# A change to a kernel

A Trainium2 kernel in raw Bass. Each change is traced through the code before it is run; then its result is given, and at the end why.

## The inputs

From the reference program:

~~~python
D_MODEL = 2048
BATCH = 1
SEQ = 512
DEPTH = 2
DEC_BATCH = 8
DEC_SEQ = 8
PAST_LEN = 1024
PAGE_SIZE = 128
N_A_LAYERS = DEPTH // 2
N_B_LAYERS = DEPTH - N_A_LAYERS
D_CONV = D_MODEL
CONV_WIDTH = 3
N_HEADS = 16
Q_LORA_RANK = 512
KV_LORA_RANK = 512
QK_NOPE_DIM = 128
QK_ROPE_DIM = 64
V_HEAD_DIM = 128
D_ATTN = N_HEADS * V_HEAD_DIM
SOFTMAX_SCALE = (QK_NOPE_DIM + QK_ROPE_DIM) ** -0.5
ROPE_THETA = 10000.0
RMS_EPS = 1e-6
Q_BLOCK = 128
kernel_name = "yoco_shortconv_mla_step"
_drawn_inputs = setup_inputs
def setup_inputs(seed: int = 0) -> dict:
    key = jax.random.key(seed)
    ks = jax.random.split(key, 26)
    f32 = jnp.float32
    n_pages = PAST_LEN // PAGE_SIZE
    n_used = DEC_BATCH * n_pages
    n_pool = n_used + max(1, n_used // 4)
    nrm = lambda k, shape, s: jax.random.normal(k, shape, f32) * s
    page_table = jax.random.permutation(ks[0], n_pool)[:n_used].reshape(DEC_BATCH, n_pages).astype(jnp.int32)
    return {
        'x_prompt': nrm(ks[1], (BATCH, SEQ, D_MODEL), 1.0),
        'x_sample': nrm(ks[2], (DEC_BATCH, DEC_SEQ, D_MODEL), 1.0),
        'state_conv': nrm(ks[3], (N_A_LAYERS, DEC_BATCH, CONV_WIDTH - 1, D_CONV), 1.0),
        'cache_ckv': nrm(ks[4], (n_pool, PAGE_SIZE, KV_LORA_RANK), 1.0),
        'cache_kpe': nrm(ks[5], (n_pool, PAGE_SIZE, QK_ROPE_DIM), 1.0),
        'page_table': page_table,
        'c_prompt': nrm(ks[6], (BATCH, D_MODEL), 1.0),
        'c_sample': nrm(ks[7], (DEC_BATCH, D_MODEL), 1.0),
        'w_ada': nrm(ks[8], (DEPTH, D_MODEL, 3 * D_MODEL), 0.5 * D_MODEL ** -0.5),
        'b_ada': nrm(ks[9], (DEPTH, 3 * D_MODEL), 0.02),
        'g_pre': 1.0 + nrm(ks[10], (DEPTH, D_MODEL), 0.02),
        'g_post': 1.0 + nrm(ks[11], (DEPTH, D_MODEL), 0.02),
        'conv_w_in': nrm(ks[12], (N_A_LAYERS, D_MODEL, 4 * D_CONV), D_MODEL ** -0.5),
        'conv_w': nrm(ks[13], (N_A_LAYERS, CONV_WIDTH, D_CONV), CONV_WIDTH ** -0.5),
        'conv_w_out': nrm(ks[14], (N_A_LAYERS, D_CONV, D_MODEL), D_CONV ** -0.5),
        'kv_g_in': 1.0 + nrm(ks[15], (D_MODEL,), 0.02),
        'kv_w_down': nrm(ks[16], (D_MODEL, KV_LORA_RANK + QK_ROPE_DIM), D_MODEL ** -0.5),
        'kv_g_latent': 1.0 + nrm(ks[17], (KV_LORA_RANK,), 0.02),
        'kv_w_up': nrm(ks[18], (KV_LORA_RANK, N_HEADS, QK_NOPE_DIM + V_HEAD_DIM), KV_LORA_RANK ** -0.5),
        'mla_w_in': nrm(ks[19], (N_B_LAYERS, D_MODEL, Q_LORA_RANK + D_ATTN), D_MODEL ** -0.5),
        'mla_g_q': 1.0 + nrm(ks[20], (N_B_LAYERS, Q_LORA_RANK), 0.02),
        'mla_w_uq': nrm(ks[21], (N_B_LAYERS, Q_LORA_RANK, N_HEADS * (QK_NOPE_DIM + QK_ROPE_DIM)), Q_LORA_RANK ** -0.5),
        'mla_w_out': nrm(ks[22], (N_B_LAYERS, D_ATTN, D_MODEL), D_ATTN ** -0.5),
    }
def setup_inputs(seed=0):
    import zlib
    import numpy as np
    out = dict(_drawn_inputs(seed))
    spreads = {}
    factors = {'g_post': 7.071, 'kv_g_in': 2.749, 'kv_g_latent': 2.977, 'mla_g_q': 8.0}
    for name, (base, spread) in spreads.items():
        noise = np.random.default_rng([zlib.crc32(name.encode()), seed]).standard_normal(out[name].shape)
        drawn = base * np.exp(spread * noise) if base else spread * noise
        out[name] = __import__('jax').numpy.asarray(drawn.astype(out[name].dtype))
    for name, factor in factors.items():
        out[name] = (out[name] * factor).astype(out[name].dtype)
    return out
~~~

## The kernel

This version passes the check below. Parts that the changes do not touch are left out, as marked.

~~~python
from contextlib import ExitStack
import numpy as np
import concourse.bass as bass
from concourse import mybir
F32 = mybir.dt.float32
F32R = mybir.dt.float32r
I32 = mybir.dt.int32
ALU = mybir.AluOpType
ACT = mybir.ActivationFunctionType
AX = mybir.AxisListType
P = 128
D = 2048
KT = D // P
TP = 512
NB, NS = 8, 8
TS = NB * NS
T = TP + TS
HALF = T // 2
H = 16
R = 512
CT = R // P
NOPE, ROPE, VD = 128, 64, 128
# ... lines 23 to 30 left out
G = 4
QT = TP // P
SO_BEGUN = G
CH = 1024
CH3 = 2 * 3 * P
CH2 = 2 * 2 * P
HK = KT // 2
PROD = 7
# ... lines 39 to 49 left out
PAIRS = KT // 2
W_PAIR = W_PLAIN + 4
W_KV = W_PAIR + PROD * (PAIRS - 1)
# ... lines 53 to 61 left out
W_GRP = W_MLA + 2 * (CT + H) + H // G
W_OUT = W_GRP + 6 * (H // G)
W_PAIR2 = W_OUT + 4
# ... lines 65 to 78 left out
class Chunk:
    def __init__(self, c, k=0, i=None):
        self.c, self.k, self.i = c, k, i
    def __add__(self, d):
        return Chunk(self.c + d, self.k, self.i)
    def at(self, d=0):
        return self.c + d if self.i is None else self.i * self.k + (self.c + d)
    @property
    def slot(self):
        return self.c % 2
    def turns(self):
        first = self.c // 2 + 1 if self.c < W_PRE else (self.c - W_KV) // 2 + (RAW_TURNS + 1)
        return first if self.i is None else self.i * (self.k // 2) + first
    def src(self):
        return self.at() if self.c < W_PRE else self.at(S_KV - W_KV)
def build(nc, wstream, adastream, x_in, small_in, cos_in, sin_in, pages, ptab, wk_in, wv_in,
          y_out, cst_out, ckv_out, kpe_out, rope_park, y_park):
    with ExitStack() as ctx:
# ... lines 97 to 100 left out
        def at(name, off, shape, dt=F32):
            n = int(np.prod(shape[1:]))
            assert off + n <= arena_floats, (name, off + n)
            return nc.alloc_sbuf_tensor_at(name, shape, dt, offset=base + 4 * off)
# ... lines 105 to 111 left out
        xo = place(KT * T)
# ... lines 113 to 125 left out
        B1 = at("tiles", bo, [P, KT * T])
        TH = at("t_hi", bo, [P, 4, HK, HALF], F32R)
        ADA_FIRST = at("ada_first_ring", bo + KT * T - 4 * CH, [P, 4, CH])
        TH2, TL2 = at("t_hi_out", xo, [P, 4, HK, HALF], F32R), at("t_lo_out", bo, [P, KT, 2, HALF], F32R)
        BH, BL = (at(f"b12_{n}", xo + i * HK * HALF, [P, HK, HALF], F32R) for i, n in enumerate(("hi", "lo")))
        WR = at("w_raw", place(2 * CH), [P, 2, CH])
        WH = at("w_hi", place(2 * CH), [P, 2, CH], F32R)
        WL = at("w_lo", place(2 * CH), [P, 2, CH], F32R)
        po = place(2 * KT * T)
        OH = at("operand_hi", po, [P, KT * T], F32R)
        OL = at("operand_lo", po + KT * T, [P, KT * T], F32R)
        CKH = at("latent_hi", po, [P, CT * TP], F32R)
        CKL = at("latent_lo", po + 2048, [P, CT * TP], F32R)
        QPE = at("q_rope_split", po + 4096, [P, G * TP], F32R)
# ... lines 140 to 147 stand in the diff
        NAT = at("page_latent", po + 5760, [P, NPG, R])
# ... lines 149 to 161 stand in the diff
        mo = place(96 * NM)
        MOD = at("mod", mo, [P, 96, NM])
        so = place(SMALL)
# ... lines 165 to 170 left out
        RC = at("rstd_columns", place(16), [P, 16])
        PTB = at("page_ids", place(NB * NPG), [1, NB * NPG], I32)
        ro = place(T)
        R0 = at("rstd0", ro, [P, T])
        uo = place(TP + 8 + NB * (NS + 2))
# ... lines 176 to 207 left out
        PS = ctx.enter_context(nc.psum_tensor("ps", [P, 8, 512], F32))
# ... lines 209 to 211 left out
        ident = small("ident")
# ... lines 213 to 216 left out
        def halves(ap):
            return ap.rearrange("p (a n) -> p a n", a=2)
# ... lines 219 to 239 left out
        def part_block(t, kh, a, lo=0, n=HK):
            return t[:, :].rearrange("p (k a n) -> p k a n", a=2, n=HALF)[:, HK * kh + lo:HK * kh + lo + n, a, :]
# ... lines 242 to 246 left out
        w_hi_ready, w_lo_ready, w_used = sem("w_hi_ready"), sem("w_lo_ready"), sem("w_used")
# ... lines 248 to 253 left out
        t_raw, t_hi, t_lo, pre_copied = (sem(n) for n in ("t_raw", "t_hi", "t_lo", "pre_copied"))
# ... lines 255 to 258 left out
        cols_made, col_roots, col_rstd = sem("cols_made"), sem("col_roots"), sem("col_rstd")
        rstd_out = sem("rstd_out")
# ... lines 261 to 263 left out
        y_hi, y_ready, gain_ready = sem("y_hi"), sem("y_ready"), sem("gain_ready")
# ... lines 265 to 289 left out
        str_done, spt_v, spt_a, spv_done, ols_ready, olt_done, olt_evac = (
            sem(n) for n in ("str_done", "spt_v", "spt_a", "spv_done", "ols_ready", "olt_done", "olt_evac"))
        wv_landed = [sem(f"wv_landed{i}") for i in range(G)]
        so_done, so_evac = sem("so_done"), sem("so_evac")
        o_hi, o_ready = sem("o_hi"), sem("o_ready")
        wo = {k: [sem(f"wo_{k}{i}") for i in range(2)] for k in ("sq", "sq_used", "evac", "scaled")}
        normed, out_normed, yout_ready, y_added = sem("normed"), sem("out_normed"), sem("yout_ready"), sem("y_added")
# ... lines 297 to 300 left out
        def _(sp):
# ... lines 302 to 439 left out
            sp.wait_ge(w_used, pair_operand(0, PAIRS - 1, 4).at(1))
            sp.wait_ge(y_parked, pairs_parked(0, PAIRS - 1))
# ... lines 442 to 444 left out
            sp.wait_ge(w_used, pair_operand(0, PAIRS - 1, 6).at(1))
# ... lines 446 to 449 left out
            sp.wait_ge(y_parked, pairs_parked(0, PAIRS))
# ... lines 451 to 474 left out
            sp.dma_start(kpe_out, KPE[0:ROPE, :]).then_inc(stored, 16)
            for n in range(W_REST + 5, W_GRP + 2):
                load_w(Chunk(n))
            def load_wk(h, s):
                sp.dma_start(WK[s][:, :], wk_in[bass.ds(h, 1), :, :].rearrange("a p n -> p (a n)")).then_inc(wk_landed[s], 16)
# ... lines 480 to 500 left out
            def group_loads(g, n, last):
                for k in range(6):
                    load_w(n + k)
                if last:
                    sp.wait_ge(tables_landed, 48)
                    sp.wait_ge(w_used, W_OUT)
# ... lines 507 to 525 left out
            def load_wv(h, s):
                sp.dma_start(WV[:, s, :], wv_in[bass.ds(h, 1), :, :].rearrange("a p n -> p (a n)")).then_inc(wv_landed[s], 16)
            sp.wait_ge(new_done, NB)
# ... lines 529 to 534 left out
            sp.wait_ge(olt_evac, NB + BEGUN)
# ... lines 536 to 540 left out
            sp.wait_ge(w_lo_ready, W_OUT + 3)
            load_pair(1, 1, 1, RA12, raw_landed[1])
            sp.wait_ge(w_lo_ready, W_OUT + 4)
# ... lines 544 to 546 left out
            sp.wait_ge(y_parked, pairs_parked(1, PAIRS - 2))
            sp.dma_start(YA[:, :], y_park[:, 8 * T:11 * T]).then_inc(x_landed[2], 16)
            sp.dma_start(YM[:, :], y_park[:, 11 * T:12 * T]).then_inc(x_landed[2], 16)
            for g, idx in enumerate((1, 2)):
                sp.wait_ge(w_used, pair_operand(1, PAIRS - 1, idx).at(1))
                sp.dma_start(X1_ODD[:, 4 * g:4 * g + 4, :], tile_pairs(y_out)[:, 4 * g:4 * g + 4, 1, :]).then_inc(x_landed[g], 16)
            sp.wait_ge(w_used, pair_operand(1, PAIRS - 1, 4).at(1))
# ... lines 554 to 563 left out
        def _(pool):
            def rest(n, width=CH):
                pool.wait_ge(w_hi_ready, n.at(1))
                pool.tensor_tensor(WL[:, n.slot, 0:width], WR[:, n.slot, 0:width], WH[:, n.slot, 0:width].bitcast(F32),
                                   ALU.subtract).then_inc(w_lo_ready, 1)
# ... lines 569 to 579 stand in the diff
                c = slice(2 * n * T, (2 * n + 1) * T)
                pool.wait_ge(out_normed, 2 * n + 1)
                pool.dma_start(y_out[:, c], B1[:, c], accum_op=ALU.add).then_inc(y_added, 16)
        @block.tensor
        def _(pe):
            def tile(n, p, ready=None, each=None, hi=OH, lo=OL, kts=KT, cols=P, split=2):
                per = kts // split
                last = None
                for q in range(split):
# ... lines 589 to 601 left out
                    pe.wait_ge(w_lo_ready, c.at(1))
# ... lines 603 to 609 left out
            def three_tiles(n, i, ready, each=None):
                for w in (WH, WL):
                    pe.wait_ge(w_hi_ready if w is WH else w_lo_ready, n.at(1))
# ... lines 613 to 636 left out
            def two_tiles(n, i):
                for w in (WH, WL):
                    pe.wait_ge(w_hi_ready if w is WH else w_lo_ready, n.at(1))
# ... lines 640 to 652 left out
            def product(c, hi, lo, bank, first, last):
# ... lines 654 to 658 left out
                pe.wait_ge(w_lo_ready, c.at(1))
# ... lines 660 to 719 left out
            def column_rstd(added, n, use):
                for s in added:
                    pe.wait_ge(s, n + BEGUN)
                for b, o in enumerate(TOKENS):
                    last = pe.matmul(PS[:, 6, b:b + 1], ACC[:, o:o + P], small("ones", 0, 1), start=True, stop=True)
                last.then_inc(cols_made, 1)
# ... lines 726 to 732 stand in the diff
                for a in range(2):
                    last = pe.matmul(PS[:, 6 + a, 0:HALF], small("ones"), TT[k % 2][:, a * HALF:(a + 1) * HALF],
                                     start=(k == 0), stop=(k == n - 1), skip_group_check=True)
# ... lines 736 to 758 left out
            def plain_part(c, banks, blocks, first, split, ready):
                pe.wait_ge(w_hi_ready, c.at(1))
                for (hi, lo), bank, halves_ready in zip(blocks, banks, ready):
                    for k in range(HK):
                        if k % (HK // 2) == 0:
                            pe.wait_ge(split, halves_ready[k // (HK // 2)])
# ... lines 765 to 767 left out
                pe.wait_ge(w_lo_ready, c.at(1))
                for (hi, lo), bank in zip(blocks, banks):
                    for k in range(HK):
                        last = pe.matmul(PS[:, bank, 0:HALF], WL[:, c.slot, k * P:(k + 1) * P], hi(k),
                                         start=False, stop=(not first and k == HK - 1), skip_group_check=True)
                last.then_inc(w_used, 1)
# ... lines 774 to 782 stand in the diff
            plain_pair(Chunk(W_PLAIN), y_ready)
            def mixed_out(kind, kh, a):
                return [lambda k: TH2[:, kind, k, :], lambda k: TL2[:, k + HK * kh, a, :]]
            U_1, U_2, U_3, U_4 = mixed_out(0, 0, 0), mixed_out(1, 1, 1), mixed_out(2, 0, 1), mixed_out(3, 1, 0)
# ... lines 787 to 821 left out
            pe.wait_ge(part_evac, evacuated(UNITS - 2 + PAIRS, "c21"))
# ... lines 823 to 831 left out
            pe.wait_ge(w_lo_ready, n.at(1))
# ... lines 833 to 855 left out
            def rope_tiles(g, n):
# ... lines 857 to 859 left out
                for w in (WH, WL):
                    if w is WL:
                        pe.wait_ge(w_lo_ready, n.at(1))
# ... lines 863 to 881 left out
            with pe.Fori(0, H // G) as g:
                n = Chunk(W_GRP, 6, g)
                def key_tiles(nn, c):
                    pe.wait_ge(w_hi_ready, nn.at(1))
                    for w in (WH, WL):
                        if w is WL:
                            pe.wait_ge(w_lo_ready, nn.at(1))
# ... lines 889 to 895 left out
                def value_tiles(nn, c):
                    pe.wait_ge(w_hi_ready, nn.at(1))
                    for w in (WH, WL):
                        if w is WL:
                            pe.wait_ge(w_lo_ready, nn.at(1))
# ... lines 901 to 909 left out
                def query_tiles(nn, c):
                    pe.wait_ge(w_hi_ready, nn.at(1))
                    for w in (WH, WL):
                        if w is WL:
                            pe.wait_ge(w_lo_ready, nn.at(1))
# ... lines 915 to 1015 left out
            def sample_turn(b):
# ... lines 1017 to 1022 left out
                pe.transpose(PS[0:NS, 6, 0:P], PRS[:, PAST:PAST + NS], ident).then_inc(str_done, 1)
# ... lines 1024 to 1034 left out
            def sample_out_turn(b, new):
# ... lines 1036 to 1039 left out
                last.then_inc(olt_done, 1)
# ... lines 1041 to 1050 left out
            sample_values(NB - 1, last=True)
            pe.wait_ge(olt_evac, NB - 1 + BEGUN)
            sample_out_turn(NB - 1, NB)
            pe.wait_ge(olt_evac, NB + BEGUN)
            with pe.Fori(0, H // G) as i:
                for s in range(G):
                    pe.wait_ge(wv_landed[s], i * 16 + 16)
                    pe.wait_ge(so_evac, i * G + (s + 1 - G + SO_BEGUN))
                    for k in range(CT):
                        last = pe.matmul(PS[:, 4 + s, 0:P].rearrange("p (b t) -> p b t", b=NB), WV[:, s, k * VD:(k + 1) * VD],
# ... lines 1061 to 1067 stand in the diff
        @block.scalar
        def _(act):
            def round_w(n, width=CH):
# ... lines 1071 to 1073 left out
                act.activation(WH[:, n.slot, 0:width], WR[:, n.slot, 0:width], ACT.Copy).then_inc(w_hi_ready, 1)
            def column_root(use):
                act.wait_ge(cols_made, 2 * use - 1)
                act.activation(RC[:, 0:6], PS[:, 6, 0:6], ACT.Sqrt, bias=RC[:, 6:7], scale=1.0 / D).then_inc(col_roots, 1)
            def root(k, reg):
                act.wait_ge(var_ready, k)
                r = RS[(reg - 1) % 2]
                act.activation(r[:, :], r[:, :], ACT.Sqrt).then_inc(root_ready, 1)
# ... lines 1082 to 1092 left out
            def split_high(kh, a, h, done):
                lo = h * (HK // 2)
                dst = part_block(OH, kh, a, lo, HK // 2) if (kh, a) != (0, 1) else BH[:, lo:lo + HK // 2, :]
                act.activation(dst, part_block(B1, kh, a, lo, HK // 2), ACT.Copy).then_inc(done, 1)
# ... lines 1097 to 1103 left out
            def round_plain(i):
# ... lines 1105 to 1107 left out
                act.activation(WH[:, c.slot, :], WR[:, i % 2, :], ACT.Copy).then_inc(w_hi_ready, 1)
            def blocks(kh, a, lo=0, n=HK):
                return X[:, :].rearrange("p (k a n) -> p k a n", a=2, n=HALF)[:, HK * kh + lo:HK * kh + lo + n, a, :]
            def mixed_hi(kind, kh, a, raw, lo=0, n=HK):
                act.wait_ge(t_raw, raw)
# ... lines 1113 to 1184 left out
            def mixed_out(kind, kh, a, raw):
                act.wait_ge(t_raw, raw)
                act.activation(TH2[:, kind, :, :], part_block(B1, kh, a), ACT.Copy).then_inc(t_hi, 1)
# ... lines 1188 to 1197 left out
            def pair_square(y, q, j, a):
                n = pair_unit(y, q)[0]
                if q == 0:
                    act.wait_ge(w_used, (W_PLAIN, W_OUT)[y] + 3 + j)
# ... lines 1202 to 1208 left out
            def pair_scale(y, q, j):
                v = pair_unit(y, q)[1]
                src, dst = pair_sources(y, q)[j], ((C11, C12), (C21, C22))[j]
                n = TP - HALF
                if q == 0:
                    act.wait_ge(gain_ready, y + 1)
                    act.wait_ge(u_done, KT)
                elif q >= 2:
                    act.wait_ge(y_parked, pairs_parked(y, q - 1))
                act.wait_ge((co, wo)[y]["sq"][j], q + 1 + (q == PAIRS - 1 and j))
                gain = AT[:, 2 * q + j, 0:1]
                last = act.activation(dst[1][v][:, 0:n], src[1][:, 0:n], ACT.Copy, scale=gain)
                if q == 0:
                    last = act.activation(dst[1][v][:, n:HALF], src[1][:, n:HALF], ACT.Copy)
                last = act.activation(dst[0][v][:, :], src[0], ACT.Copy, scale=gain)
                last.then_inc((co, wo)[y]["evac"][j], 1)
# ... lines 1225 to 1228 left out
            def pair_rounds(y, q):
# ... lines 1230 to 1239 left out
                if q == 1:
                    mixed_out(3, 1, 0, 11 + 4 * y)
# ... lines 1242 to 1249 left out
                if q < PAIRS - 1:
                    round_part(pair_operand(y, q, 7), RA11, raw_landed[0], pair_raw(y, q + 1, 0))
            def pair_stage(y):
# ... lines 1253 to 1258 stand in the diff
                    round_w(Chunk(W_KV))
# ... lines 1260 to 1271 stand in the diff
                if k >= 2:
                    act.wait_ge(x1sq_used[k % 2], k // 2)
                act.activation(TT[k % 2][:, :], X[:, k * T:(k + 1) * T], ACT.Square).then_inc(x1sq[k % 2], 1)
                act.activation(OH[:, k * T:(k + 1) * T], X[:, k * T:(k + 1) * T], ACT.Copy, scale=small("gin", k, 1)).then_inc(xg_hi, 1)
                if k % 2 and k >= 3:
                    round_w(Chunk(W_KV + k // 2 + 1))
            root(2, 3)
            def h1_prompt(q):
                act.wait_ge(h1_normed, q + 1)
                for k in range(HG * q, HG * q + HG):
                    h = B1[:, k * T:k * T + TP]
                    act.activation(h, h, ACT.Identity, bias=MOD[:, 48 + k, 0:1], scale=AT[:, k, 0:1]).then_inc(h1_prompt_done, 1)
            def h1_high(q):
                act.wait_ge(h1_raw, q + 1)
                for k in range(HG * q, HG * q + HG):
# ... lines 1287 to 1291 left out
                    act.activation(OH[:, k * T:(k + 1) * T], B1[:, k * T:(k + 1) * T], ACT.Copy).then_inc(h1_hi, 1)
# ... lines 1293 to 1310 left out
            for i in range(CT // 2):
                n = Chunk(W_MLA + 2 + 4 * i)
                for j in range(2):
# ... lines 1314 to 1318 left out
                    act.activation(halves(TT[j][:, :]), pair(j), ACT.Square).then_inc(qa_sq[j], 1)
                    act.activation(halves(QA[:, (2 * i + j) * T:(2 * i + j + 1) * T]), pair(j), ACT.Copy).then_inc(qa_evac[j], 1)
                if i == 0:
                    root(3, 4)
            def gate_tiles(i, n, between=None):
                for j in range(2):
# ... lines 1325 to 1329 left out
                    act.activation(halves(dst), pair(j), ACT.Silu).then_inc(z1_evac[j], 1)
# ... lines 1331 to 1353 left out
            for r in range(2):
                act.activation(KHH[r * ROPE:(r + 1) * ROPE, :], KPE[0:ROPE, 0:TP], ACT.Copy).then_inc(latents_hi, 1)
# ... lines 1356 to 1393 left out
            def sample_exps(b, first):
# ... lines 1395 to 1401 left out
                act.activation(PRS[:, PAST:PAST + NS], MX[:, 16:24], ACT.Exp, bias=MX[:, 4:5], scale=SCALE,
# ... lines 1403 to 1411 left out
            sample_probs(0)
            with act.Fori(1, NB) as b:
                sample_exps(b, False)
# ... lines 1415 to 1424 stand in the diff
            round_w(Chunk(W_OUT + 2))
            round_w(Chunk(W_OUT + 3))
# ... lines 1427 to 1430 left out
        def _(dve):
# ... lines 1432 to 1442 left out
            def loop(first, end, per, body):
                before = steps[0]
                with dve.Fori(first, end) as i:
                    steps[1] = (i, per, first)
                    body(i)
                    assert steps[0] == before + per, (steps[0] - before, per)
                    steps[1] = None
                steps[0] = before + per * (end - first)
            def rstd(k, n, reg):
                r = RS[(reg - 1) % 2]
                dve.wait_ge(stat_done, k)
                dve.tensor_scalar(halves(r[:, :]), PS[:, 6:8, 0:HALF], 1.0 / n, EPS, ALU.mult, ALU.add).then_inc(var_ready, 1)
                dve.wait_ge(root_ready, k)
                step(dve.reciprocal(r[:, :], r[:, :]))
            def column_rstd(use):
                dve.wait_ge(col_roots, use)
                dve.reciprocal(RC[:, 8:14], RC[:, 0:6]).then_inc(col_rstd, 1)
                dve.wait_ge(cols_made, 2 * use)
# ... lines 1461 to 1463 left out
            def mod_bias(n, dst, bias):
                dve.wait_ge(ada_turned, n)
                dve.tensor_tensor(dst, TURN[:, :, 0:NM].rearrange("p (a k) n -> p a k n", a=2) if len(dst.shape) == 4 else TURN[:, :, 0:NM],
                                  bias, ALU.add).then_inc(mod_done, 1)
# ... lines 1468 to 1471 left out
            def modulate(tile, k, shift, raw, prompt=True):
# ... lines 1473 to 1477 left out
                dve.tensor_tensor(s, s, MOD[:, shift + k, 1:NM].unsqueeze(2).broadcast_to([P, NB, NS]), ALU.add).then_inc(raw, 1)
            def rest(k, hi_done, n, ready):
                dve.wait_ge(hi_done, n)
                c = slice(k * T, (k + 1) * T)
                dve.tensor_tensor(OL[:, c], B1[:, c], OH[:, c].bitcast(F32), ALU.subtract).then_inc(ready, 1)
            for s in (*co["sq_used"], *wo["sq_used"], *qa_sq_used, kv_sq_used, qlat_evac, o_done, olt_evac):
                dve.sem_inc(s, BEGUN)
            dve.sem_inc(so_evac, SO_BEGUN)
            def blocks(t, kh, a, lo, n):
                return t[:, :].rearrange("p (k a n) -> p k a n", a=2, n=HALF)[:, HK * kh + lo:HK * kh + lo + n, a, :]
            raws = [0]
            def mix(out, x, y, lo, n):
                dve.tensor_tensor(blocks(X, *out, lo, n), blocks(X, *x, lo, n), blocks(X, *y, lo, n), ALU.subtract).then_inc(t_raw, 1)
                raws[0] += 1
                dve.wait_ge(t_raw, raws[0])
# ... lines 1493 to 1498 left out
            def mixed_lo(kind, kh, a, hi, raw, lo, n=HK // 2):
                dve.wait_ge(t_hi, hi)
                dve.wait_ge(t_raw, raw)
                dve.tensor_tensor(TL[:, HK * kh + lo:HK * kh + lo + n, a, :], blocks(X, kh, a, lo, n),
                                  TH[:, kind, lo:lo + n, :].bitcast(F32), ALU.subtract).then_inc(t_lo, 1)
# ... lines 1504 to 1507 left out
            def part_lo(c, raw):
                dve.wait_ge(w_hi_ready, c.at(1))
                dve.tensor_tensor(WL[:, c.slot, :], raw, WH[:, c.slot, :].bitcast(F32), ALU.subtract).then_inc(w_lo_ready, 1)
# ... lines 1511 to 1515 left out
            for i in range(ADA0):
# ... lines 1517 to 1528 left out
                for k in (2 * i, 2 * i + 1):
                    c = slice(k * T, (k + 1) * T)
                    dve.wait_ge(h_hi, k + 1)
                    dve.tensor_tensor(OL[:, c], X[:, c], OH[:, c].bitcast(F32), ALU.subtract).then_inc(h_ready, 1)
# ... lines 1533 to 1542 left out
            dve.wait_ge(w_lo_ready, W_PRE)
# ... lines 1544 to 1547 left out
            def conv_inputs(m):
# ... lines 1549 to 1552 left out
                dve.tensor_tensor(US[:, :, 2:2 + NS], toks(C12[1][:, TP - HALF:HALF]), toks(C22[1][:, TP - HALF:HALF]), ALU.mult).then_inc(u_done, 1)
# ... lines 1554 to 1581 left out
            def modulation(m):
# ... lines 1583 to 1585 left out
                mod_bias(m + (ADA0 + 1), MOD[:, bass.ds(m * AT4 + 2 * KT, AT4), :],
                         SM[:, bass.ds(m * AT4 + (2 * KT + o), AT4)].unsqueeze(2).broadcast_to([P, AT4, NM]))
            lows = [0, 0]
            def y_low(kh, a, h):
                lows[0] += 1
                split_low(kh, a, h, (y_hi, lows[0]), y_ready)
            def o_low(kh, a, h):
                lows[1] += 1
                split_low(kh, a, h, (o_hi, lows[1]), o_ready)
            def split_low(kh, a, h, rounded, done):
                dve.wait_ge(*rounded)
                lo = h * (HK // 2)
# ... lines 1598 to 1603 stand in the diff
                part_lo(operand(m, u, 1), RS1[:, :])
                if first:
                    mixed_lo(1, 1, 1, 3, 7, HK // 2)
                part_sum(RA21[:, :], RA11, RA21[:, :], ALU.subtract, (raw_landed[0], n * 16 + (PART_TURNS + 16)), (part_sums, summed(n, 1)))
                part_sum(RA11, RS1[:, :], RA11, ALU.subtract, (part_sums, summed(n, 3)), (w_lo_ready, operand(m, u, 1).at(1)))
                part_lo(operand(m, u, 2), RA11)
                consume(1)
                part_lo(operand(m, u, 3), RA12)
                part_sum(RA12, RA12, RA11, ALU.subtract, (part_sums, summed(n, 2)), (w_lo_ready, operand(m, u, 3).at(1)))
# ... lines 1613 to 1619 left out
                dve.tensor_tensor(C12[v][:, :], PS[:, b, 0:HALF], P1[v][:, :], ALU.add).then_inc(part_evac, 1)
                part_lo(operand(m, u, 4), RA21[:, :])
                if first:
                    mixed_lo(3, 1, 0, 5, 7, 0, HK)
# ... lines 1624 to 1635 stand in the diff
                dve.wait_ge(w_used, operand(m, u, 5).at(1))
                dve.tensor_tensor(C12[v][:, :], PS[:, c, 0:HALF], C12[v][:, :], ALU.add).then_inc(part_evac, 1)
                if not last:
                    part_lo(operand(m, u, 7), RA11)
# ... lines 1640 to 1647 stand in the diff
            def from_first(m):
                def consume(slot):
                    if slot == 1:
# ... lines 1651 to 1671 left out
            loop(1, KT - 1, 5, conv)
# ... lines 1673 to 1676 left out
            part_lo(Chunk(W_PLAIN + 1), WR[:, 1, :])
            for h in range(2):
                for a in range(2):
                    y_low(1, a, h)
            part_lo(Chunk(W_PLAIN + 2), WR[:, 0, :])
            modulation(KT - 1)
            dve.wait_ge(mod_done, ADA0 + KT)
# ... lines 1684 to 1693 stand in the diff
                dve.tensor_tensor(TL2[:, HK * kh:HK * (kh + 1), a, :], part_block(B1, kh, a), TH2[:, kind, :, :].bitcast(F32),
# ... lines 1695 to 1701 stand in the diff
                mix_out((1, 1), (1, 1), (0, 0))
                mixed_out(0, 0, 0, 6 + 4 * y, 10 + 4 * y)
                n = pair_unit(y, 1)[0]
# ... lines 1705 to 1710 stand in the diff
                dve.tensor_tensor(ACC[:, :], ACC[:, :], SQ[j][:, :], ALU.add).then_inc((co, wo)[y]["sq_used"][j], 1)
                dve.wait_ge((co, wo)[y]["sq_used"][j], q + 1 + BEGUN)
            def pair_half(y, a):
                q, s = PAIRS - 1, (co, wo)[y]
                dve.wait_ge(s["sq"][1], q + 2 - a)
                c = slice(a * HALF, (a + 1) * HALF)
                last = dve.tensor_tensor(ACC[:, c], ACC[:, c], SQ[1][:, c], ALU.add)
                if a == 0:
                    last.then_inc(s["sq_used"][1], 1)
            def pair_samples(y, q, j):
                dve.wait_ge((co, wo)[y]["evac"][j], q + 1 + BEGUN)
                b = toks((C12, C22)[j][pair_unit(y, q)[1]][:, TP - HALF:HALF])
                dve.tensor_tensor(b, b, AT[:, 2 * q + j, 1:NM].unsqueeze(2).broadcast_to([P, NB, NS]), ALU.mult).then_inc((co, wo)[y]["scaled"][j], 1)
            def pair_sums(y, q):
# ... lines 1725 to 1732 stand in the diff
                pair_add(y, q - 1, 0)
                pair_samples(y, q - 1, 0)
                part_lo(pair_operand(y, q, 3), RA12)
                part_sum(RA12, RA12, RA11, ALU.subtract, (part_sums, summed(n, 2)), (w_lo_ready, pair_operand(y, q, 3).at(1)))
                if q == 1:
                    mixed_out(2, 0, 1, 8 + 4 * y, 11 + 4 * y)
# ... lines 1739 to 1745 left out
                dve.tensor_tensor(C12[v][:, :], PS[:, b, 0:HALF], P1[v][:, :], ALU.add).then_inc(part_evac, 1)
                part_lo(pair_operand(y, q, 4), RA21[:, :])
                if q == 1:
                    mixed_out(3, 1, 0, 9 + 4 * y, 11 + 4 * y)
                pair_add(y, q - 1, 1)
                part_lo(pair_operand(y, q, 5), RA12)
                pair_samples(y, q - 1, 1)
                dve.wait_ge(w_used, pair_operand(y, q, 4).at(1))
                dve.tensor_tensor(C22[v][:, :], PS[:, b, 0:HALF], P1[v][:, :], ALU.add).then_inc(part_evac, 1)
                part_lo(pair_operand(y, q, 6), RA22[:, :])
                dve.wait_ge(part_evac, evacuated(n, "u3"))
                dve.wait_ge(part_copied, copied_to(n, "p5"))
                dve.tensor_tensor(C22[v][:, :], C22[v][:, :], P5[v][:, :], ALU.add).then_inc(part_evac, 1)
                dve.wait_ge(w_used, pair_operand(y, q, 5).at(1))
                dve.tensor_tensor(C12[v][:, :], PS[:, c, 0:HALF], C12[v][:, :], ALU.add).then_inc(part_evac, 1)
                if q < PAIRS - 1:
                    part_lo(pair_operand(y, q, 7), RA11)
# ... lines 1763 to 1776 stand in the diff
            def residual(r, which, s, before, ready, end=None):
                for j in range(2):
                    dve.wait_ge(s["scaled"][j], KT // 2)
                def add(n):
                    c = slice(which[n] * T, (which[n] + 1) * T)
                    dve.wait_ge(normed, before + n + 1)
                    dve.tensor_tensor(X[:, c], X[:, c], B1[:, c], ALU.add).then_inc(ready, 1)
                    if end:
                        end(n)
                for n, t in enumerate(which):
# ... lines 1787 to 1795 stand in the diff
                    c = slice((t - 1) * T, t * T)
                    dve.wait_ge(xg_hi, t)
                    if t == 3:
                        dve.wait_ge(y_parked, pairs_parked(0, PAIRS))
# ... lines 1800 to 1806 stand in the diff
            step(dve.memset(ACC[:, :], 0.0))
            rstd(2, D, 3)
            def latent(t):
                dve.tensor_tensor(halves(CKV[:, t * T:(t + 1) * T]), pair(t), halves(R0[:, :]), ALU.mult).then_inc(kv_evac, 1)
            def latent_square(t):
                dve.wait_ge(kv_sq, t + 1)
                dve.tensor_tensor(ACC[:, :], ACC[:, :], TT[t % 2][:, :], ALU.add).then_inc(kv_sq_used, 1)
                dve.wait_ge(kv_sq_used, t + 1 + BEGUN)
            dve.wait_ge(w_used, W_KV + W_THREE)
            for t in range(3):
                latent(t)
            def h1(q):
                tiles = B1[:, HG * q * T:HG * (q + 1) * T].rearrange("p (k n) -> p k n", n=T)
                x = X[:, HG * q * T:HG * (q + 1) * T].rearrange("p (k n) -> p k n", n=T)
                dve.tensor_tensor(tiles, x, R0[:, :].unsqueeze(1).broadcast_to([P, HG, T]), ALU.mult).then_inc(h1_normed, 1)
# ... lines 1822 to 1826 left out
                dve.tensor_tensor(samples, samples, mine(MOD, 48), ALU.add).then_inc(h1_raw, 1)
# ... lines 1828 to 1836 left out
            dve.tensor_tensor(halves(KPE[0:ROPE, :]), pair(2, ROPE), halves(R0[0:ROPE, :]), ALU.mult).then_inc(kv_evac, 1)
            dve.wait_ge(kv_evac, CT + 1)
            rstd(3, R, 4)
            for t in range(CT):
                c = CKV[:, t * T:(t + 1) * T]
                dve.scalar_tensor_tensor(out=c, in0=c, scalar=small("glat", t, 1), in1=R1[:, :],
                                         op0=ALU.mult, op1=ALU.mult).then_inc(ckv_ready, 1)
# ... lines 1844 to 1851 left out
            def qa_squares(i):
                for j in range(2):
                    dve.wait_ge(qa_sq[j], i + 1)
                    dve.tensor_tensor(ACC[:, :], ACC[:, :], TT[j][:, :], ALU.add).then_inc(qa_sq_used[j], 1)
# ... lines 1856 to 1860 left out
            for k in range(CT):
                c = QA[:, k * T:(k + 1) * T]
                dve.scalar_tensor_tensor(out=c, in0=c, scalar=small("gq", k, 1), in1=R0[:, :],
                                         op0=ALU.mult, op1=ALU.mult).then_inc(qn_raw, 1)
            for k in range(CT):
                c = slice(k * T, (k + 1) * T)
                dve.wait_ge(latents_hi, k + 1)
                dve.tensor_tensor(QNL[:, c], QA[:, c], QNH[:, c].bitcast(F32), ALU.subtract).then_inc(latents_ready, 1)
            a1, a2, b1, b2 = ROT
            for g in range(H // G):
# ... lines 1871 to 1875 left out
                dve.tensor_tensor(halves(b2[:, :]), pair(2), halves(SIN[:, :]), ALU.mult).then_inc(rope_evac, 1)
                dve.wait_ge(rope_evac, g + 1)
                dve.tensor_tensor(a1[:, :], a1[:, :], a2[:, :], ALU.subtract)
                dve.tensor_tensor(b1[:, :], b1[:, :], b2[:, :], ALU.add).then_inc(rope_turned, 1)
# ... lines 1880 to 1891 left out
            for k in range(CT):
                dve.wait_ge(latents_hi, CT + k + 1)
                dve.tensor_tensor(CKL[:, k * TP:(k + 1) * TP], CKV[:, k * T:k * T + TP],
                                  CKH[:, k * TP:(k + 1) * TP].bitcast(F32), ALU.subtract).then_inc(latents_ready, 1)
# ... lines 1896 to 1900 left out
            dve.tensor_tensor(KL0[0:ROPE, :], KPE[0:ROPE, 0:TP], KHH[0:ROPE, :].bitcast(F32), ALU.subtract).then_inc(latents_ready, 1)
            def group(g):
# ... lines 1903 to 1918 left out
                def out(j):
                    dve.wait_ge(pv_done, g * G + (j + 1 + BEGUN))
                    o = B1[:, bass.ds(g * (G * T) + j * T, TP)]
                    dve.tensor_tensor(o, PS[:, 7, :], o, ALU.mult).then_inc(o_done, 1)
                def sample_query(j):
# ... lines 1924 to 1926 left out
                    copy(dst, src.rearrange("p k (b t) -> p k b t", b=NB)).then_inc(qlat_evac, 1)
                for h in range(G):
                    dve.wait_ge(q_hi, g * G + (h + 1))
                    dve.scalar_tensor_tensor(out=halves(QNLO[:, h, :]), in0=pair(h), scalar=SCALE,
                                             in1=halves(QNHI[:, h, :].bitcast(F32)), op0=ALU.mult, op1=ALU.subtract).then_inc(q_lo, 1)
                for h in range(G):
                    dve.wait_ge(k_hi, g * G + (h + 1))
                    dve.tensor_tensor(KTL[:, h * TP:(h + 1) * TP], PS[:, h, :], KTH[:, h * TP:(h + 1) * TP].bitcast(F32),
                                      ALU.subtract).then_inc(k_lo, 1)
# ... lines 1936 to 1951 left out
            def sample_prepare(b, first):
# ... lines 1953 to 1957 left out
                copy(PGB[:, 2, 0:CT * P].rearrange("p (k n) -> p k n", k=CT)[:, :, 0:NS],
                     CKVS[:, :, bass.ds(b * NS, NS)]).then_inc(sq_ready, 1)
            def sample_maxima(b):
# ... lines 1961 to 1966 left out
                dve.tensor_scalar(MX[:, 4:5], MX[:, 3:4], -SCALE, None, ALU.mult).then_inc(s_bias, 1)
            def sample_new(b, first):
# ... lines 1969 to 1971 left out
                dve.tensor_copy(CKN[:, :], PS[0:NS, 3, :]).then_inc(new_evac, 1)
            def sample_probs(b, first):
# ... lines 1974 to 1981 left out
                dve.tensor_copy(PTN[:, :], PS[0:NS, 6, 0:P]).then_inc(spt_v, 1)
            def sample_out(b):
                dve.wait_ge(olt_done, b + 1)
# ... lines 1985 to 1998 left out
            loop(1, NB - 1, 4, batch)
            batch(NB - 1, True)
            sample_out(NB - 1)
            def sample_gate(i):
                for s in range(G):
                    dve.wait_ge(so_done, i * G + (s + 1))
# ... lines 2005 to 2015 stand in the diff
            scale_table(48 + 2 * KT, ("gpost", KT), 0.0)
            step(dve.memset(ACC[:, :], 0.0))
# ... lines 2018 to 2023 left out
            def add(t):
                dve.wait_ge(out_normed, t + 1)
                x = X1_ODD[:, t // 2, :]
                dve.tensor_tensor(x, x, B1[:, t * T:(t + 1) * T], ALU.add).then_inc(yout_ready, 1)
            for t in range(KT):
                out = B1[:, t * T:(t + 1) * T]
# ... lines 2030 to 2076 left out
    before = W_MIX - W_MLA
# ... lines 2078 to 2102 left out
        np.eye(P, dtype=np.float32), np.ones((P, P), np.float32), mask, mask8], axis=1)
# ... lines 2104 to 2134 left out
~~~

## The check

Each version is built for the chip and then run in the instruction-level simulator with its race detector on. The run must end, and the outputs must be finite and agree with the reference within bounds. A version can fail by a data race, a semaphore race, a deadlock, NaN or inf, wrong values, a read of memory that it has not written, or a refusal by the build. The simulator fills memory that was never written with NaN and refuses most reads of bytes that still belong to an earlier tile.

## Change 1, to the kernel above

~~~diff
--- before.py
+++ after.py
@@ -140,8 +140,8 @@
         KTL = at("k_nope_lo", po + 6144, [P, G * TP], F32R)
         QNHI = at("q_nope_hi", po + 8192, [P, G, T], F32R)
         V = at("values", po + 10496, [P, QT, G * VD])
-        QLAT = at("q_lat", po + 12544, [P, CT, NB, P])
-        QPS = at("q_rope_sample", po + 16640, [ROPE, NB, H, NS])
+        QLAT = at("q_lat", po + 14336, [P, CT, NB, P])
+        QPS = at("q_rope_sample", po + 12544, [ROPE, NB, H, NS])
         PGA = at("page_t", po, [P, 6, PGT])
         OLS = at("sample_out_latent", po + 3840, [P, R])
         CKN = at("new_latent", po + 4352, [NS, R])
@@ -149,13 +149,13 @@
         PTS = at("probs_t_sample", po + 9856, [P, NPG * P])
         PTN = at("probs_t_new", po + 10880, [NS, P])
         QS = at("q_batch", po + 11008, [P, CT * P + P])
-        WV = at("wv_ring", po, [P, G, CT * VD])
+        WV = at("wv_ring", xo + 4608, [P, G, CT * VD])
         ao = place(4 * CH)
         ADA_RING = at("ada_ring", ao, [P, 2, CH])
         RA22, RS1 = at("a22", ao + 2 * CH, [P, CH]), at("s1", ao + 3 * CH, [P, CH])
         COS = at("cos", ao, [P, T])
         SIN = at("sin", ao + T, [P, T])
-        WK = [at("wk0", ao, [P, CT * P]), at("wk1", ao + CT * P, [P, CT * P]), at("wk2", po + 17664, [P, CT * P])]
+        WK = [at("wk0", ao, [P, CT * P]), at("wk1", ao + CT * P, [P, CT * P]), at("wk2", po + 13568, [P, CT * P])]
         CKV = at("latent", ao + 2 * T, [P, CT * T])
         QNLO = at("q_nope_lo", ao + 2 * T, [P, G, T], F32R)
         KPE = at("k_rope", ao + 2 * T + CT * T, [P, T])
@@ -569,11 +569,11 @@
             with pool.Fori(0, W_PRE // 2) as i:
                 rest(Chunk(0, 2, i), CH2)
                 rest(Chunk(1, 2, i), CH2)
-            pool.wait_ge(w_lo_ready, W_KV)
+            pool.wait_ge(w_lo_ready, W_KV + 2)
             assert (W_PAIR2 - W_KV) % 2
-            with pool.Fori(0, (W_PAIR2 - W_KV) // 2) as i:
-                rest(Chunk(W_KV, 2, i))
-                rest(Chunk(W_KV + 1, 2, i))
+            with pool.Fori(0, (W_PAIR2 - W_KV) // 2 - 1) as i:
+                rest(Chunk(W_KV + 2, 2, i))
+                rest(Chunk(W_KV + 3, 2, i))
             rest(Chunk(W_PAIR2 - 1))
             pool.wait_ge(x_parked, 16)
             for n in range(KT // 2):
@@ -726,7 +726,7 @@
                 pe.wait_ge(col_rstd, use)
                 for b, o in enumerate(TOKENS):
                     a, o = b // 3, o - b // 3 * HALF
-                    last = pe.matmul(PS[:, 6 + a, o:o + P], RC[:, 8 + b:9 + b].broadcast_to([P, P]), ident, start=True, stop=True)
+                    last = pe.transpose(PS[:, 6 + a, o:o + P], RC[:, 8 + b:9 + b].broadcast_to([P, P]), ident)
                 last.then_inc(cols_made, 1)
             def add_squares(ready, used, k, n):
                 pe.wait_ge(ready[k % 2], k // 2 + 1)
@@ -774,9 +774,11 @@
             pe.wait_ge(u_done, KT)
             pe.wait_ge(part_evac, evacuated(UNITS - 2, "c21"))
             B12 = [lambda k: BH[:, k, :], lambda k: BL[:, k, :]]
-            def plain_pair(first, split):
+            def plain_pair(first, split, free=None):
                 early, late = ((1, 2), (3, 4)), ((5, 7), (6, 8))
                 plain_part(first, (0, 1), (B11, B12), True, split, early)
+                if free:
+                    pe.wait_ge(*free)
                 plain_part(first + 1, (2, 7), (B11, B12), True, split, early)
                 plain_part(first + 2, (0, 1), (B21, B22), False, split, late)
                 plain_part(first + 3, (2, 7), (B21, B22), False, split, late)
@@ -1061,7 +1063,7 @@
                                          QLAT[:, k, :, bass.ds(i * (G * NS) + (s // 2) * (2 * NS), 2 * NS)],
                                          start=(k == 0), stop=(k == CT - 1))
                     last.then_inc(so_done, 1)
-            plain_pair(Chunk(W_OUT), o_ready)
+            plain_pair(Chunk(W_OUT), o_ready, (so_evac, H + SO_BEGUN))
             for q in range(1, PAIRS):
                 pair_products(1, q)
             column_rstd(wo["sq_used"], PAIRS, 2)
@@ -1253,6 +1255,7 @@
                 for q in range(1, PAIRS):
                     pair_rounds(y, q)
                 q = PAIRS - 1
+                act.activation(RC[:, 7:8], RC[:, 6:7], ACT.Sqrt)
                 pair_square(y, q, 0, 0)
                 pair_square(y, q, 0, 1).then_inc((co, wo)[y]["sq"][0], 1)
                 if y == 0:
@@ -1260,12 +1263,12 @@
                 pair_scale(y, q, 0)
                 pair_square(y, q, 1, 1).then_inc((co, wo)[y]["sq"][1], 1)
                 pair_square(y, q, 1, 0).then_inc((co, wo)[y]["sq"][1], 1)
-                pair_scale(y, q, 1)
                 if y == 0:
                     round_w(Chunk(W_KV + 1))
+                pair_scale(y, q, 1)
             pair_stage(0)
             column_root(1)
-            act.wait_ge(cols_made, 2)
+            act.wait_ge(normed, 1)
             act.activation(halves(R1[:, :]), PS[:, 6:8, 0:HALF], ACT.Copy).then_inc(rstd_out, 1)
             for k in range(KT):
                 act.wait_ge(x1_ready, k + 1)
@@ -1415,10 +1418,13 @@
                 sample_out(b - 1)
                 sample_probs(b)
             sample_out(NB - 1)
+            act.wait_ge(olt_done, NB)
+            for h in range(2):
+                split_high(0, 0, h, o_hi)
+            act.wait_ge(so_evac, H // 2 + SO_BEGUN)
+            for h in range(2):
+                split_high(0, 1, h, o_hi)
             act.wait_ge(so_evac, H + SO_BEGUN)
-            for a in range(2):
-                for h in range(2):
-                    split_high(0, a, h, o_hi)
             for h in range(2):
                 for a in range(2):
                     split_high(1, a, h, o_hi)
@@ -1598,6 +1604,13 @@
                 hi, dst = ((part_block(t, kh, a, lo, HK // 2) for t in (OH, OL)) if (kh, a) != (0, 1)
                            else (t[:, lo:lo + HK // 2, :] for t in (BH, BL)))
                 dve.tensor_tensor(dst, part_block(B1, kh, a, lo, HK // 2), hi.bitcast(F32), ALU.subtract).then_inc(done, 1)
+            def mix_out(out, x, y):
+                dve.tensor_tensor(part_block(B1, *out), part_block(B1, *x), part_block(B1, *y), ALU.subtract).then_inc(t_raw, 1)
+                raws[0] += 1
+                dve.wait_ge(t_raw, raws[0])
+            def mix_first(y):
+                dve.wait_ge((y_ready, o_ready)[y], 4)
+                mix_out((0, 0), (0, 1), (0, 0))
             def unit(m, u, consume, last=False, first=False):
                 n, v = 2 * m + u, u
                 b, c = (1, 2) if u else (4, 5)
@@ -1624,12 +1637,16 @@
                 consume(3)
                 part_lo(operand(m, u, 5), RA12)
                 consume(4)
+                if last:
+                    y_low(0, 0, 0)
                 dve.wait_ge(w_used, operand(m, u, 4).at(1))
                 dve.tensor_tensor(C22[v][:, :], PS[:, b, 0:HALF], P1[v][:, :], ALU.add).then_inc(part_evac, 1)
+                if last:
+                    y_low(0, 0, 1)
                 part_lo(operand(m, u, 6), RA22[:, :])
                 if last:
-                    y_low(0, 0, 0)
-                    y_low(0, 0, 1)
+                    y_low(0, 1, 0)
+                    y_low(0, 1, 1)
                 dve.wait_ge(part_evac, evacuated(n, "u3"))
                 dve.wait_ge(part_copied, copied_to(n, "p5"))
                 dve.tensor_tensor(C22[v][:, :], C22[v][:, :], P5[v][:, :], ALU.add).then_inc(part_evac, 1)
@@ -1640,8 +1657,7 @@
                     part_sum(RS1[:, :], RA21[:, :], RS1[:, :], ALU.add, (a21_landed, n * 32 + (A21_TURNS + 64)), (part_sums, summed(n, 4)))
                 else:
                     part_lo(Chunk(W_PLAIN), WR[:, 0, :])
-                    y_low(0, 1, 0)
-                    y_low(0, 1, 1)
+                    mix_first(0)
                 dve.wait_ge(w_used, operand(m, u, 6).at(1))
                 dve.tensor_tensor(C21[v][:, :], PS[:, b, 0:HALF], P1[v][:, :], ALU.add).then_inc(part_evac, 1)
                 dve.wait_ge(part_evac, evacuated(n, "c21"))
@@ -1684,10 +1700,6 @@
             scale_table(2 * KT, ("gpost", 0), 0.0)
             step(dve.memset(ACC[:, :], 0.0))
             dve.sem_inc(gain_ready, 1)
-            def mix_out(out, x, y):
-                dve.tensor_tensor(part_block(B1, *out), part_block(B1, *x), part_block(B1, *y), ALU.subtract).then_inc(t_raw, 1)
-                raws[0] += 1
-                dve.wait_ge(t_raw, raws[0])
             def mixed_out(kind, kh, a, hi, raw):
                 dve.wait_ge(t_hi, hi)
                 dve.wait_ge(t_raw, raw)
@@ -1695,7 +1707,6 @@
                                   ALU.subtract).then_inc(t_lo, 1)
             def pair_begin(y, between=None):
                 dve.wait_ge((y_ready, o_ready)[y], 8)
-                mix_out((0, 0), (0, 1), (0, 0))
                 mix_out((0, 1), (1, 1), (0, 1))
                 if between:
                     between()
@@ -1705,6 +1716,7 @@
                 part_sum(RS1[:, :], RA21[:, :], RS1[:, :], ALU.add, (a21_landed, n * 32 + (A21_TURNS + 32)))
                 mix_out((1, 0), (1, 0), (1, 1))
                 part_lo(pair_operand(y, 1, 0), RA11)
+                mixed_out(1, 1, 1, 7 + 4 * y, 11 + 4 * y)
             pair_begin(0, lambda: part_lo(Chunk(W_PLAIN + 3), WR[:, 1, :]))
             def pair_add(y, q, j):
                 dve.wait_ge((co, wo)[y]["sq"][j], q + 1)
@@ -1725,8 +1737,6 @@
                 n, v, _ = pair_unit(y, q)
                 b, c = (1, 2) if v else (4, 5)
                 part_lo(pair_operand(y, q, 1), RS1[:, :])
-                if q == 1:
-                    mixed_out(1, 1, 1, 7 + 4 * y, 11 + 4 * y)
                 part_sum(RA21[:, :], RA11, RA21[:, :], ALU.subtract, (raw_landed[0], pair_raw(y, q, 0)), (part_sums, summed(n, 1)))
                 part_sum(RA11, RS1[:, :], RA11, ALU.subtract, (part_sums, summed(n, 3)), (w_lo_ready, pair_operand(y, q, 1).at(1)))
                 part_lo(pair_operand(y, q, 2), RA11)
@@ -1763,14 +1773,19 @@
                     part_sum(RS1[:, :], RA21[:, :], RS1[:, :], ALU.add, (a21_landed, n * 32 + (A21_TURNS + 64)), (part_sums, summed(n, 4)))
                 else:
                     pair_add(y, q, 0)
-                    pair_half(y, 1)
+                    if y == 0:
+                        part_lo(Chunk(W_KV), WR[:, W_KV % 2, :])
                 dve.wait_ge(w_used, pair_operand(y, q, 6).at(1))
                 dve.tensor_tensor(C21[v][:, :], PS[:, b, 0:HALF], P1[v][:, :], ALU.add).then_inc(part_evac, 1)
                 dve.wait_ge(part_evac, evacuated(n, "c21"))
+                if q == PAIRS - 1:
+                    pair_half(y, 1)
             def pair_stage(y):
                 for q in range(1, PAIRS):
                     pair_sums(y, q)
                 pair_half(y, 0)
+                if y == 0:
+                    part_lo(Chunk(W_KV + 1), WR[:, (W_KV + 1) % 2, :])
                 for j in range(2):
                     pair_samples(y, PAIRS - 1, j)
             pair_stage(0)
@@ -1787,9 +1802,12 @@
                     if t % 4 == 0:
                         dve.wait_ge(x_landed[t // 4], 64 if t < 12 else 80)
                     c = slice(t * T, (t + 1) * T)
-                    dve.tensor_tensor(halves(B1[:, c]), halves(B1[:, c]), r, ALU.mult).then_inc(normed, 1)
-                    if n:
-                        add(n - 1)
+                    if n == 1:
+                        dve.wait_ge(rstd_out, 1)
+                    factor = r if n else PS[:, 6:8, 0:HALF]
+                    dve.tensor_tensor(halves(B1[:, c]), halves(B1[:, c]), factor, ALU.mult).then_inc(normed, 1)
+                    if n != 1:
+                        add(max(n - 1, 0))
                 add(len(which) - 1)
             def rest_xg(t):
                 if t:
@@ -1800,7 +1818,6 @@
                     dve.scalar_tensor_tensor(out=OL[:, c], in0=X[:, c], scalar=small("gin", t - 1, 1), in1=OH[:, c].bitcast(F32),
                                              op0=ALU.mult, op1=ALU.subtract).then_inc(xg_ready, 1)
             column_rstd(1)
-            dve.wait_ge(rstd_out, 1)
             residual(halves(R1[:, :]), range(KT), co, 0, x1_ready, rest_xg)
             rest_xg(KT)
             scale_table(48 + KT, ("gpre", KT), 1.0)
@@ -2005,11 +2022,15 @@
                     o = toks(B1[:, bass.ds(i * (G * T) + (s * T + TP), TS)])
                     mine = toks(PS[:, 4 + s, 0:P])[:, :, s % 2 * NS:(s % 2 + 1) * NS]
                     dve.tensor_tensor(o, mine, o, ALU.mult).then_inc(so_evac, 1)
-            loop(0, H // G, 0, sample_gate)
+            for h in range(2):
+                o_low(0, 0, h)
+            loop(0, H // G // 2, 0, sample_gate)
+            dve.wait_ge(so_evac, H // 2 + SO_BEGUN)
+            for h in range(2):
+                o_low(0, 1, h)
+                loop(H // G // 2 + h, H // G // 2 + h + 1, 0, sample_gate)
             dve.wait_ge(so_evac, H + SO_BEGUN)
-            for a in range(2):
-                for h in range(2):
-                    o_low(0, a, h)
+            mix_first(1)
             for h in range(2):
                 for a in range(2):
                     o_low(1, a, h)
~~~

### Trace

1. The hunks, in order.
   - Memory map: QLAT moves to po+14336, QPS to po+12544, WV to xo+4608, wk2 to po+13568.
   - Pool: its low-part loop starts at W_KV+2 with one trip fewer.
   - PE `column_rstd`: matmul becomes transpose, banks 6 and 7.
   - `plain_pair`: gains `free`, used with so_evac for W_OUT.
   - ACT: a Sqrt into RC[:,7:8]; `round_w(W_KV+1)` before `pair_scale(y,q,1)`; the R1 copy waits on normed; `split_high(0,*)` moves earlier.
   - DVE: `mix_out` and `mix_first` move up; `y_low` and `mixed_out(1)` move earlier; `part_lo` for W_KV and W_KV+1 is new; `pair_half(y,1)` moves later; the first residual reads PSUM; `o_low` interleaves with `sample_gate`.

2. Space. QPS holds 8*16*8 = 1024 floats, 12544..13568. wk2 holds 512, up to 14080. QLAT holds 4*8*128 = 4096, 14336..18432, which is exactly the end of `place(2 * KT * T)`. V ends at 10496+2048 = 12544. The printed names do not collide.

3. WV holds 2048 floats, xo+4608..6656. BH is xo..2304 and BL is 2304..4608, so both are disjoint. TH2 kind 2 is 4608..6912 and does overlap. Can ACT write kind 2 while PE reads WV? Kind 2 rests on the mix of (0,1) in `pair_begin`, after `dve.wait_ge(so_evac, H + SO_BEGUN)`, and that needs every so_done. Closed. The lines giving the earlier tenant of xo are left out.

4. Early `split_high(0,0)`. It writes OH for k 0..7, a=0: po..4320, over PGA and OLS (3840..4352). ACT first waits `olt_done, NB`, signalled by PE after the last transposes of OLS; matmuls complete in program order, so PGA reads are finished too. DVE's OL(0,0) is po+9216..13536, over the end of NAT, PTS, PTN, QS, V and QPS. It waits on o_hi 1 and 2, hence on the same point. QLAT, still read by the so loop, starts at 14336. At its old 12544 it would have been overwritten; the move clears that.

5. Is the data of B1 final? Block (0,0) is columns 0..287, prompt only; gating touches 512..575. Block (0,1) for heads 0..7 waits for `H // 2 + SO_BEGUN` = 12. `loop(0, 2)` gates heads 0..7 and adds 8 to 4. Then h=0 runs i=2 and h=1 runs i=3, so all 16 heads are gated once and so_evac ends at 20.

6. Does that interleaving hang? PE at i=3, s=3 needs so_evac 12+4 = 16, meaning 12 heads evacuated (i=0..2). DVE reaches that after `o_low(0,1,0)`, which needs o_hi 3 from ACT at so_evac 12. No cycle. BL at 2304..4608 is written beside WV reads at 4608 and above, disjoint. Part one of `plain_pair` uses banks 0 and 1; banks 2 and 7 wait on so_evac 20, so bank 7 is free of the gate read.

7. Last conv unit. The sums fix the weight order: A11, S1, S1-A11, A12, A11-A21, A12-S2, A22. By the mixes, kind 0 feeds operand 1, kind 1 operand 2, kind 2 operand 4, kind 3 operand 6. `y_low(0,0,0)` now precedes the wait on operand 4. It writes OL(0,0), the low part of B11, needed only by operand 0, and the wait on `w_used` for earlier operands lies behind it through y_hi. BL is written by `y_low(0,1,*)`; if the low mixed parts lie in X, kind 2 is the last user, and these calls still follow `dve.wait_ge(w_used, operand(m, u, 4).at(1))`. The call order of y_low is unchanged, so `lows` matches y_hi. ACT's place for `split_high(0,1)` in the last unit is left out.

8. `mix_first(0)` writes B1(0,0) in place. It needs all readers of (0,0) finished: y_ready 4 follows four low parts, each after its high part. B1 k 0..7 is bo..4608, while kind 3 in TH starts at bo+6912, so operand 6 is untouched. It remains the eighth t_raw, before 9, 10 and 11, so each wait value keeps its meaning. In `mix_first(1)` the same holds with o_ready 4.

9. `mixed_out(1,...)` now precedes part_lo of operand 1. Could ACT's seventh t_hi need that low part? Formerly DVE also waited t_hi 7 before the RA11 sum for operand 2, so ACT gives it before rounding operand 2. Rounding operand 1 needs RS1, already summed, and `w_used` of the plain part, whose low part was issued. T2 is read last by the (1,0) mix, and the call waits raw 11+4y. No printed cycle.

10. Low parts of W_KV and W_KV+1. DVE makes both; Pool waits `W_KV + 2` and then handles W_KV+2, +3, and so on. Its last looped pair ends where it did before: start two later, one trip fewer. So w_lo_ready gets every count once and ordered. DVE's first wait needs ACT's `round_w(Chunk(W_KV))`, issued after squares of C11, read from PSUM, and of C12, which DVE has evacuated. The second needs `w_used` of operand 6, and ACT's prior square of C21, evacuated before `pair_half(y, 0)`. `pair_half(y,1)` waits q+1, then `pair_half(y,0)` q+2, matching ACT's order. Does the load of W_KV+1 sit behind `y_parked, pairs_parked(0, PAIRS)`? That would be a cycle, since `pair_scale(y,q,1)` now follows the round. Those loads are left out, so no fault is shown.

11. `pe.transpose` takes RC broadcast and ident: in.T @ identity gives RC[j] in every row, as before. Both sides are fp32, and the output goes to PSUM, as the Trainium skill's TensorE page has it. RC[:,7:8] collides with neither 0:6, 6:7 nor 8:14. The writer of RC[:,6:7] is left out.

12. Residual. At n=0 DVE reads `PS[:, 6:8, 0:HALF]` after `cols_made, 2`, with only one PSUM input. ACT reads the same banks after `normed, 1`, so the two reads do not meet; the Trainium skill's PSUM page counts read against read as a collision. DVE waits `rstd_out, 1` at n=1 before using R1. Adds: n=0 gives add(0), n=1 none, n=2 add(1), n=15 add(14), then add(15). Each runs once, and `rest_xg(0)` waits for nothing. PE's square sums in banks 6 and 7 follow ACT's squares, issued after the copy.

13. Weighing. No printed line yields a fault. The riskiest new access is the early write of OH/OL(0,0) over sample buffers during the so loop; `act.wait_ge(olt_done, NB)` and the new offsets of QLAT and WV close it. Residual doubt sits in the unseen load order around W_KV+1 and the earlier use of xo+4608. The forecast is a pass.

Verdict before the run: it passes the check (chance of passing: 76 in 100).

### Result

The version passed the check. It also gave the right result on a Trainium2 chip.

## Why change 1 passed

A near version failed with a data race:

~~~text
PsumBankConflict: PSUM bank conflict (core 0): PE WRITE(ps) and the earlier DVE READ(ps) both use PSUM bank 7, partitions 0-31, and nothing orders them: the earlier instruction is DVE instruction #1684 and engine PE is only synchronized with DVE instructions through #1680.
Prior Instruction I-14668 : DVE TensorTensor wait:S[so_done]>=16 out=[dt.float32@tiles_61_set+9152:[[9216, 128], [1, 64]]] in=[dt.float32@ps_set+3592:[[4096, 128], [16, 8], [1, 8]], dt.float32@tiles_61_set+9152:[[9216, 128], [1, 64]]] op=AluOpType.mult  update:S[so_evac]++1
[cut]
~~~

From that version to this one:

~~~diff
--- before.py
+++ after.py
@@ -775,7 +775,9 @@
             pe.wait_ge(part_evac, evacuated(UNITS - 2, "c21"))
             B12 = [lambda k: BH[:, k, :], lambda k: BL[:, k, :]]
-            def plain_pair(first, split):
+            def plain_pair(first, split, free=None):
                 early, late = ((1, 2), (3, 4)), ((5, 7), (6, 8))
                 plain_part(first, (0, 1), (B11, B12), True, split, early)
+                if free:
+                    pe.wait_ge(*free)
                 plain_part(first + 1, (2, 7), (B11, B12), True, split, early)
                 plain_part(first + 2, (0, 1), (B21, B22), False, split, late)
@@ -1062,5 +1064,5 @@
                                          start=(k == 0), stop=(k == CT - 1))
                     last.then_inc(so_done, 1)
-            plain_pair(Chunk(W_OUT), o_ready)
+            plain_pair(Chunk(W_OUT), o_ready, (so_evac, H + SO_BEGUN))
             for q in range(1, PAIRS):
                 pair_products(1, q)
~~~

Change 1 issues `o_low(0, 1, h)` before the last gates. The fourth `o_ready` now precedes the gate loop for i=3, whose reads use `PS[:, 4 + s, 0:P]`, up to bank 7. The second `plain_part` of `plain_pair(Chunk(W_OUT), o_ready, ...)` writes banks 2 and 7 and asks only for `o_ready` up to 4. The order is kept by `pe.wait_ge(*free)` with `(so_evac, H + SO_BEGUN)`, that is 20, reached only when all 16 heads are gated.

The near version differs only in lacking that wait. Its message names a PE write and the earlier DVE read in bank 7. The read waits `so_done>=16`. Its offset 3592 is 7*512 + 8, so s=3, and B1 offset 9152 is 15*576 + 512, head 15: the last gate. PE was ordered only through DVE #1680, four before #1684; #1680 is likely the last `o_low(0, 1, 1)`.

Before the change, every `o_low` stood behind all the gates and `dve.wait_ge(so_evac, H + SO_BEGUN)`, so `o_ready` alone carried the order. The deciding rule, in the message and on the Trainium skill's PSUM page, is that two engines must be ordered on a bank and quadrant, even at different addresses. The page says the chip raises `PSUM_COLLISION`; the near version on a chip is not run.

The trace in hindsight. The forecast was right. Step 6 decided it: "banks 2 and 7 wait on so_evac 20, so bank 7 is free of the gate read". Step 13 nevertheless named a different place, the early OH/OL writes, as the riskiest. Steps 3, 7, 10 and 11 leaned on left-out lines: the earlier tenant of xo, ACT's place for `split_high(0,1)` and the home of the low mixed parts, the load order around W_KV+1, and the writer of RC[:,6:7]. The pass shows that none of these broke the check, and the chip result was also right.

To carry over. When a producer's ready increment is moved ahead of the last PSUM reads on the same engine, check every consumer that used that increment as its only proof that the bank was free, and look for a separate wait on the evacuation count.
